# A change to a kernel

A Trainium2 kernel in Tile for eight cores. Each change is traced through the code before it is run; then its result is given, and at the end why.

## The inputs

From the reference program:

~~~python
D_MODEL = 1024
BATCH = 1
SEQ = 512
DEPTH = 2
N_MIXERS = 2
D_FF = ((8 * D_MODEL // 3 + 127) // 128) * 128
HALF_STEP = 0.5
RMS_EPS = 1e-6
MASK_VALUE = -1e30
NSA_HEAD_DIM = 64
NSA_HEADS = D_MODEL // NSA_HEAD_DIM
NSA_KV_HEADS = NSA_HEADS // 4
NSA_GROUP = NSA_HEADS // NSA_KV_HEADS
CMP_BLOCK = 32
CMP_STRIDE = 16
CMP_HIDDEN = NSA_HEAD_DIM
SEL_BLOCK = 64
N_SELECT = 16
WINDOW = 512
Q_BLOCK = 32
FORCED_SCORE = 1e4
NSA_IN = NSA_HEADS * NSA_HEAD_DIM + 6 * NSA_KV_HEADS * NSA_HEAD_DIM + 3 * NSA_HEADS
RWKV_HEAD_DIM = 64
RWKV_HEADS = D_MODEL // RWKV_HEAD_DIM
DECAY_LORA = max(32, int(round(1.8 * D_MODEL ** 0.5 / 32)) * 32)
AAA_LORA = max(32, int(round(1.8 * D_MODEL ** 0.5 / 32)) * 32)
GATE_LORA = max(32, int(round(0.6 * D_MODEL ** 0.8 / 32)) * 32)
GN_EPS = 64e-5
RWKV_IN = 3 * D_MODEL + DECAY_LORA + AAA_LORA + GATE_LORA
kernel_name = 'hybrid_nsa_rwkv7_macaron_sandwich'
_first_inputs = setup_float32
_narrow_inputs = setup_float32
~~~

The reference program's inputs, by name, type and shape, before any split over the cores:

~~~text
x: bfloat16 [1, 512, 1024]
ffn1_norm_pre: bfloat16 [2, 1024]
ffn1_w_gu: bfloat16 [2, 1024, 5632]
ffn1_w_down: bfloat16 [2, 2816, 1024]
ffn1_norm_post: bfloat16 [2, 1024]
mix_norm_pre: bfloat16 [2, 1024]
nsa_w_in: bfloat16 [1, 1024, 2608]
nsa_pe_k: bfloat16 [1, 32, 64]
nsa_w_ck1: bfloat16 [1, 32, 64, 64]
nsa_w_ck2: bfloat16 [1, 64, 64]
nsa_pe_v: bfloat16 [1, 32, 64]
nsa_w_cv1: bfloat16 [1, 32, 64, 64]
nsa_w_cv2: bfloat16 [1, 64, 64]
nsa_w_out: bfloat16 [1, 1024, 1024]
rwkv_mu: bfloat16 [1, 6, 1024]
rwkv_w_in: bfloat16 [1, 1024, 3360]
rwkv_w0: bfloat16 [1, 1024]
rwkv_w_w2: bfloat16 [1, 64, 1024]
rwkv_a0: bfloat16 [1, 1024]
rwkv_w_a2: bfloat16 [1, 64, 1024]
rwkv_w_g2: bfloat16 [1, 160, 1024]
rwkv_k_k: bfloat16 [1, 1024]
rwkv_k_a: bfloat16 [1, 1024]
rwkv_r_k: bfloat16 [1, 16, 64]
rwkv_gn_w: bfloat16 [1, 1024]
rwkv_gn_b: bfloat16 [1, 1024]
rwkv_w_out: bfloat16 [1, 1024, 1024]
mix_norm_post: bfloat16 [2, 1024]
ffn2_norm_pre: bfloat16 [2, 1024]
ffn2_w_gu: bfloat16 [2, 1024, 5632]
ffn2_w_down: bfloat16 [2, 2816, 1024]
ffn2_norm_post: bfloat16 [2, 1024]
~~~

## The kernel

This version passes the check below. Parts that the changes do not touch are left out, as marked.

~~~python
import math
import ml_dtypes
import numpy as np
import concourse.bass as bass
import concourse.tile as tile
from concourse import mybir
ACT = mybir.ActivationFunctionType
ALU = mybir.AluOpType
AX = mybir.AxisListType
BF = mybir.dt.bfloat16
F32 = mybir.dt.float32
NEG = -1e30
S = 512
HT = 128
NCH = S // HT
J = HT // 8
NP = HT // 128
FS = 352
MT = [(0, 128), (128, 128), (256, 96)]
# ... lines 20 to 22 left out
def input_shard_spec():
    eight = ("core_a", "core_b", "hbm")
    return {
# ... lines 26 to 34 left out
        "rwkv_gn_b": (None, eight),
        "rwkv_r_k": (None, eight, None),
        "rwkv_w_w2": (None, None, eight),
# ... lines 38 to 43 stand in the diff
    eye = np.eye(128, dtype=np.float32)
    head = np.kron(np.eye(2), np.ones((64, 64)))
    i = np.arange(128)
# ... lines 47 to 61 left out
    parts = [
# ... lines 63 to 65 left out
        ("m_su", both(low.T)), ("m_iu", both(low.T + np.eye(64))), ("eye64", both(np.eye(64))),
# ... lines 67 to 73 left out
    big = _bf(np.concatenate([a for _, a in parts], 1))
    first = _bf(np.concatenate([eye, np.ones((128, 128)) / 1024.0], 1))
# ... lines 76 to 87 left out
    for c in range(8):
        for h in range(2):
            s = np.float32(2.0 ** (-8.0 * (2 * c + h + 1) / 16))
            rest = s
            for j in range(3):
                b = np.float32(_bf(rest))
# ... lines 94 to 112 stand in the diff
    big_d = nc.inline_tensor(big_np, name="c_big")
    first_d = nc.inline_tensor(first_np, name="c_first")
    kaug_d = nc.inline_tensor(kaug_np, name="c_kaug")
# ... lines 116 to 119 left out
    V, A, T = nc.vector, nc.scalar, nc.tensor
    from contextlib import ExitStack
    with ExitStack() as es:
        pool = es.enter_context(tc.sbuf_pool(name="keep", bufs=1))
        work = es.enter_context(tc.sbuf_pool(name="work", bufs=2))
        psum = es.enter_context(tc.psum_pool(name="psum", bufs=1))
        def keep(name, shape, dt=BF):
            return pool.tile(shape, dt, name=name)
        def wk(tag, shape, dt=BF, bufs=2):
            return work.tile(shape, dt, name=tag, tag=tag, bufs=bufs)
        def ps(shape, dt=F32):
            return psum.tile(shape, dt, name="ps", tag="ps", bufs=6)
        def px(shape, dt=F32):
# ... lines 133 to 138 stand in the diff
        xa = [wr2[:].rearrange("p k f -> p (k f)")[:, 1024 * t:1024 * t + 1024] for t in range(4)]
        for t in range(4):
            ld(out=xa[t], in_=ins["x"][0, 128 * t:128 * t + 128, :])
        first = keep("first", [128, 256])
        grow = keep("grow", [12, 1024])
        nc.scalar.dma_start(out=first[:], in_=first_d[:, :])
        GI = {}
        gains = ["ffn1_norm_pre", "ffn1_norm_post", "mix_norm_pre", "mix_norm_post", "ffn2_norm_pre", "ffn2_norm_post"]
        for n, k in enumerate(gains):
# ... lines 148 to 151 left out
        queue = []
        gates = []
        def paced(inst):
            if gates:
                tc.add_manual_dep(inst.ins, gates[-1].name,
                                  mybir.DependencyInfo(mybir.DependencyClass.Sync, mybir.DependencyReason.DATA),
                                  reason="paced load")
        def load_gu(l, w, half):
            if half == 0:
                wgu[l, w] = pool.tile([128, 8, 2 * FS], BF, name=f"wgu{l}{w}", tag=f"wgu{w}", bufs=1)
            src = ins[f"ffn{w}_w_gu"][l]
            paced(ld(out=wgu[l, w][:, :, half * FS:(half + 1) * FS],
                     in_=src[:, bass.ds(pid * FS + half * 2816, FS)].rearrange("(k p) f -> p k f", p=128)))
        def load_dn(l, w):
            wdn[l, w] = pool.tile([128, 3, 1024], BF, name=f"wdn{l}{w}", tag=f"wdn{w}", bufs=1)
# ... lines 167 to 169 left out
        def queue_ffn(l, w):
            queue.append(lambda: load_gu(l, w, 0))
            queue.append(lambda: load_gu(l, w, 1))
            queue.append(lambda: load_dn(l, w))
# ... lines 174 to 178 left out
        for c in range(NCH):
            ld(out=xs[J * c:J * c + J, :], in_=ins["x"][0, bass.ds(pid * J + c * HT, J), :])
# ... lines 181 to 185 left out
        ident = first[:, 0:128]
        mean1024 = first[:, 128:256]
# ... lines 188 to 192 left out
        for j, base in enumerate([1536, 2048, 1024, 1280, 1792, 2304]):
# ... lines 194 to 211 left out
        qaug = [keep(f"qaug{c}", [73, 2, HT]) for c in range(NCH)]
        for c in range(NCH):
            ld(out=qaug[c][64:73, :, :],
               in_=qrows_d[bass.ds(pid * 9, 9), :].rearrange("r (h q) -> r h q", h=2))
        wno = keep("wno", [128, 1024])
        ld(out=wno[:], in_=ins["nsa_w_out"][0])
        queue_ffn(0, 2)
# ... lines 219 to 222 left out
        wg2 = keep("wg2", [128, 2, 128])
        rrow = keep("rrow", [7, 128])
        RI = {}
        for n, k in enumerate(["rwkv_w0", "rwkv_a0", "rwkv_k_k", "rwkv_k_a", "rwkv_gn_w", "rwkv_gn_b", "rwkv_r_k"]):
            RI[k] = n
        wro = keep("wro", [128, 1024])
# ... lines 229 to 238 left out
        def load_rest():
            paced(ld(out=wl2[0:64, :], in_=ins["rwkv_w_w2"][0]))
            paced(ld(out=wl2[64:128, :], in_=ins["rwkv_w_a2"][0]))
# ... lines 242 to 251 stand in the diff
        NSEM = 2 * NCH * 6
        cc = es.enter_context(tc.collective(
            replica_groups=GR, shared_outs=[t[:] for t in agb + a2d], sems=NSEM))
# ... lines 255 to 258 left out
        def bc_tok(g):
            return g.unsqueeze(2).to_broadcast([128, 8, J])
        def v3(t):
            return t.rearrange("p (d j) -> p d j", j=J)
        gt = keep("gt", [128, 8, 18], F32)
        pg = px([128, 8, 2], BF)
# ... lines 265 to 267 left out
        hres = [None] * NCH
        uc = keep("uc", [128, 8, S + 1])
        def first_norm(t):
            sq = wk("x_sq", [128, 1024], BF, bufs=1)
            ss = wk("x_ss", [128, 1], F32, bufs=4)
            A.activation(sq[:], xa[t], ACT.Square, accum_out=ss[:])
            A.activation(ss[:], ss[:], ACT.Ln, bias=RMS_EPS, scale=1.0 / 1024)
# ... lines 275 to 280 stand in the diff
                ks = slice(4 * half, 4 * half + 4)
                for d in range(4 * half, 4 * half + 4):
# ... lines 283 to 288 stand in the diff
                T.transpose(pt[:, d, :], xs[:, 128 * d:128 * d + 128], ident[0:64, 0:64])
            for c in range(NCH):
                h = wk(f"h{c}", [128, HT], F32)
                V.tensor_copy(v3(h[:]), pt[:, :, J * c:J * c + J])
                hres[c] = h
            pgr = px([128, 8, 12], BF)
# ... lines 295 to 301 left out
        ghalf = keep("ghalf", [128, 8, 4], F32)
        def gain(k, l):
            if k.startswith("ffn") and k.endswith("post"):
# ... lines 305 to 313 stand in the diff
            ln = wk("ln" + tag, [128, J], F32)
            A.activation(ln[:], pm[:], ACT.Ln, bias=RMS_EPS)
            rs = wk("rs" + tag, [128, J], F32)
            A.activation(rs[:], ln[:], ACT.Exp, scale=-0.5)
            return rs[:].unsqueeze(1).to_broadcast([128, 8, J])
# ... lines 319 to 327 stand in the diff
        def a2a_send(c, src):
            sem = next_sem()
            inc = cc.remote_dma_broadcast_einops(a2d[c][:], src[:], remote_sem=sem, rearrange="R p S f -> S p R f")
            cc.wait_inc(sem, inc, acquire=[a2d[c][:]])
        def reduce_and_norm(c, gpost):
            acc = px([128, HT])
            for r in range(8):
# ... lines 335 to 343 stand in the diff
            V.tensor_tensor(h[:], t[:], hres[c][:], op=ALU.add)
            hres[c] = h
        def final_send(c):
            hb = wk(f"hb{c}", [128, HT], BF, bufs=1)
            G = HT // 128
# ... lines 349 to 369 stand in the diff
            if evac_i[0] % 2:
                if scale is None:
                    A.copy(o, i)
                else:
                    A.mul(o, i, scale)
            else:
                if scale is None:
                    V.tensor_copy(o, i)
                else:
                    V.tensor_scalar(o, i, scale, None, op0=ALU.mult)
        def project_out(c, pieces):
# ... lines 381 to 396 stand in the diff
            hT = wk("hT", [128, 3, HT])
            for m, (o, sz) in enumerate(MT):
# ... lines 399 to 405 stand in the diff
                V.tensor_scalar(e[:sz], e[:sz], 1e18, None, op0=ALU.min)
                q = wk("ffl", [128, HT], F32, bufs=3)
                A.activation(q[:sz], e[:sz], ACT.Ln, bias=1.0)
                s = wk("ffs", [128, HT], BF, bufs=3)
                A.activation(s[:sz], q[:sz], ACT.Exp, scale=-1.0)
# ... lines 411 to 418 stand in the diff
        vsel = [keep(f"vsel{b}", [128, 4, 65]) for b in range(2)]
        ngate = keep("gates", [128, 4, 6], F32)
        pbias = keep("pbias", [128, 2], F32)
        validf = keep("validf", [128, 2], F32)
        def nsa_prepare():
            for c in range(NCH):
                nc.gpsimd.memset(vcmps[c][:, 64:65], 1.0)
            for b in range(2):
                nc.gpsimd.memset(vsel[b][:, :, 64:65], 1.0)
            V.tensor_copy(validf[:], con("valid"))
            pp = px([128, 32], BF)
            T.transpose(pp[:], per[:], ident[0:32, 0:32])
            pet = keep("pet", [128, 32])
            V.tensor_copy(pet[:], pp[:])
            pb = px([128, 1])
            for i in range(32):
                T.matmul(pb[:], wck[:, i, :], pet[:, i:i + 1], start=i == 0, stop=i == 31)
            V.tensor_copy(pbias[:, 0:1], pb[:])
            V.tensor_scalar(pbias[:, 1:2], pb[:], -1.0, None, op0=ALU.mult)
        def nsa(c):
            q = qaug[c]
            lo = c * HT
            def proj(col, dst):
                for k in range(8):
                    T.matmul(dst, wn[:, k, col:col + 128], uview(c, k), start=k == 0, stop=k == 7)
            pq = ps([128, HT])
            proj(0, pq[:])
            A.mul(q[0:64, 0, :], pq[0:64, :], 0.125)
            V.tensor_scalar(q[0:64, 1, :], pq[64:128, :], 0.125, None, op0=ALU.mult)
            pk = ps([128, HT])
            proj(128, pk[:])
            A.copy(kaug[1][0:64, lo:lo + HT], pk[0:64, :])
            V.tensor_copy(kaug[2][0:64, lo:lo + HT], pk[64:128, :])
# ... lines 452 to 457 stand in the diff
            for k in range(8):
                T.matmul(pv[:], uc[:, k, 1 + lo:1 + lo + HT], wn[:, k, 384:518], start=k == 0, stop=k == 7)
            evac(vsel[0][:, c, 0:64], pv[:, 0:64])
            evac(vsel[1][:, c, 0:64], pv[:, 64:128])
            ge = wk("ge", [128, 6], F32)
# ... lines 463 to 468 stand in the diff
            ph = ps([128, 16])
            for i in range(32):
                st = 16 * n0 + i
                T.matmul(ph[:, 0:nn], wck[:, i, :], kcvc[:, st:st + 16 * (nn - 1) + 1:16], start=i == 0, stop=i == 31)
            ce = wk("ce", [128, 16], F32)
            A.activation(ce[:, 0:nn], ph[:, 0:nn], ACT.Exp, scale=-1.0, bias=pbias[:, 1:2])
# ... lines 475 to 486 stand in the diff
            for h in range(2):
                T.matmul(p0[:, h, 0:n1], q[:, h, :], kaug[0][:, 0:n1], start=True, stop=False)
                T.matmul(p0[:, h, 0:n1], ident, con("mc")[:, 32 * c:32 * c + n1], start=False, stop=True)
            V.tensor_reduce(nm[:, :, 0:1], p0[:, :, 0:n1], AX.X, ALU.max, negate=True)
            per = max(1, 2 * (256 // nk)) if nk <= 256 else 1
            hb = [(h, b) for h in range(2) for b in (1, 2)]
            for g in range(0, 4, per):
                p1 = ps([128, per, nk])
                for i, (h, b) in enumerate(hb[g:g + per]):
                    T.matmul(p1[:, i, :], q[:, h, :], kaug[b][:, 0:nk], start=True, stop=False)
                    T.matmul(p1[:, i, nk - 128:nk], ident, con("tri_qk"), start=False, stop=True)
                if per == 4:
                    V.tensor_reduce(nm[:, :, 1:3], p1[:].rearrange("p (h b) k -> p h b k", h=2), AX.X, ALU.max, negate=True)
# ... lines 500 to 509 stand in the diff
                     con("mct")[0:32, lo:lo + HT].unsqueeze(1).to_broadcast([32, 2, HT]), start=False, stop=True)
            pcb = wk("pcb", [32, 2, HT])
            A.activation(pcb[0:n1], pc0[0:n1], ACT.Exp)
            prob = []
            for kb in range(c + 1):
                p2 = ps([128, 2, 2, HT])
                for b in (1, 2):
                    T.matmul(p2[:, b - 1], kaug[b][:, 128 * kb:128 * kb + 128], q[:], start=True, stop=kb < c)
                    if kb == c:
                        T.matmul(p2[:, b - 1], ident, con("tri_kq").unsqueeze(1).to_broadcast([128, 2, 128]),
                                 start=False, stop=True)
# ... lines 521 to 526 stand in the diff
                for b in range(2):
                    for kb in range(c + 1):
                        T.matmul(po[:, h, 1 + b, :], prob[kb][:, b, h, :], vsel[b][:, kb, :], start=kb == 0, stop=kb == c)
# ... lines 530 to 533 left out
                V.tensor_tensor(sc[:, :, 0], sc[:, :, 0], validf[:], op=ALU.mult)
            og = wk("og", [128, 2, 3, 64])
            V.tensor_tensor(og[:], po[:, :, :, 0:64], sc[:].unsqueeze(3).to_broadcast([128, 2, 3, 64]), op=ALU.mult)
# ... lines 537 to 547 stand in the diff
            pg2 = px([128, 8, 18], BF)
            nc.gpsimd.memset(uc[:, :, 0:1], 0.0)
            for d in range(8):
                T.transpose(pg2[:, d, 0:6], mu[:, 128 * d:128 * d + 128], ident[0:6, 0:6])
            V.tensor_copy(gt[:, :, 12:18], pg2[:, :, 0:6])
            cols = [(0, 128, 0), (128, 128, 1), (256, 128, 2), (384, 64, 3), (448, 64, 4), (512, 160, 5)]
            mub = keep("mub", [128, 8, 6])
# ... lines 555 to 563 stand in the diff
            V.tensor_copy(rv[:, 0:7], pr[:])
            V.tensor_scalar(rv[:, 7:8], rv[:, 0:1], -1.0, None, op0=ALU.mult)
            V.tensor_scalar(rv[:, 8:9], rv[:, 1:2], -1.0, None, op0=ALU.mult)
            V.tensor_scalar(rv[:, 9:10], rv[:, 3:4], -1.0, 1.0, op0=ALU.mult, op1=ALU.add)
            s32 = wk("s32", [128, 64], F32)
            sb = wk("sb", [128, 64], BF, bufs=6)
            nc.gpsimd.memset(s32[:], 0.0)
            nc.gpsimd.memset(sb[:], 0.0)
            Sst[0] = (s32, sb)
        def rwkv(c):
            lo = c * HT
# ... lines 575 to 580 stand in the diff
                    T.matmul(dst, wr2[:, k, o:o + w], uc[:, k, lo:lo + HT], start=False, stop=k == 7)
            def f32(n, bufs=2):
                return wk("rw_" + n, [128, HT], F32, bufs=bufs)
            def b16(n, bufs=2):
                return wk("rw_" + n, [128, HT], BF, bufs=bufs)
            def sigmoid(dst, src, e, l, scale=1.0, bias=None, mul=1.0, rows=slice(0, 128)):
                if bias is None:
# ... lines 588 to 593 left out
            pwa = ps([128, HT])
            proj(384, 128, pwa[:])
            e0, l0 = f32("e", 2), f32("l", 2)
            th = b16("th")
            sigmoid(th[0:64], pwa[0:64, :], e0, l0, scale=2.0, mul=2.0, rows=slice(0, 64))
            V.tensor_scalar(th[0:64], th[0:64], -1.0, None, op0=ALU.add)
            V.tensor_copy(th[64:128], pwa[64:128, :])
            pkk = ps([128, HT])
            proj(128, 128, pkk[:])
            k32 = f32("k32")
# ... lines 604 to 609 stand in the diff
            V.tensor_scalar(ssm[:], pss[:], 1e-24, None, op0=ALU.max)
            A.activation(ssm[:], ssm[:], ACT.Ln, scale=float(2 ** 20))
            rn = f32("rn")
            A.activation(rn[:], ssm[:], ACT.Exp, scale=-0.5, bias=10 * LN2)
            pw = ps([128, HT])
            T.matmul(pw[:], wl2[0:64, :], th[0:64], start=True, stop=True)
            pa = ps([128, HT])
            T.matmul(pa[:], wl2[64:128, :], th[64:128], start=True, stop=True)
            lw = f32("lw")
            e1, l1 = f32("e", 2), f32("l", 2)
            sigmoid(lw[:], pw[:], e1, l1, bias=rv[:, 7:8], mul=math.exp(-0.5))
# ... lines 621 to 634 stand in the diff
            proj(640, 32, pg2[:])
            gh = wk("rw_gh", [128, 2, HT], BF, bufs=2)
            e3, l3 = f32("e", 2), f32("l", 2)
# ... lines 638 to 648 stand in the diff
            V.tensor_scalar(km[:], a32[:], col("rwkv_k_a"), rv[:, 9:10], op0=ALU.mult, op1=ALU.add)
            V.tensor_tensor(km[:], km[:], k32[:], op=ALU.mult)
            cum = f32("cum")
            V.tensor_tensor_scan(cum[:], con("scan"), lw[:], 0.0, op0=ALU.mult, op1=ALU.add)
# ... lines 653 to 659 left out
            aT, bT, kT, rT = b16("aT"), b16("bT"), b16("kT"), b16("rT")
            V.tensor_tensor(aT[:], kk[:], pm[:], op=ALU.mult)
            ka = f32("e", 2)
            V.tensor_tensor(ka[:], kk[:], a32[:], op=ALU.mult)
            V.tensor_tensor(bT[:], ka[:], Pi[:], op=ALU.mult)
            V.tensor_tensor(kT[:], km[:], Pi[:], op=ALU.mult)
# ... lines 666 to 671 stand in the diff
            V.tensor_tensor(bon[:], pbn[:], vT[:], op=ALU.mult)
            ptk = ps([128, NP, 4, 128], BF)
            for pr in range(NP):
                for j, x in enumerate((aT, bT, kT, vT)):
                    T.transpose(ptk[:, pr, j, :], x[:, 128 * pr:128 * pr + 128], ident)
# ... lines 677 to 682 stand in the diff
                return x[hs(h), 128 * pr + 64 * p:128 * pr + 64 * p + 64]
            def outer(x, y):
                banks = [ps([128, NP, 64]) for _ in range(2)]
                for pr, p, h in combos:
                    T.matmul(banks[h][hs(p), pr, :], chan(x, pr, p, h), chan(y, pr, p, h), start=True, stop=True)
                return banks
# ... lines 689 to 692 left out
            def masked(banks, n, mask):
                o = wk("rw_" + n, [128, NP, 2, 64])
                for h in range(2):
                    V.tensor_tensor(o[:, :, h, :], banks[h][:], con(mask).unsqueeze(1).to_broadcast([128, NP, 64]), op=ALU.mult)
                return o
            def by_parity():
                return [ps([128, NP, 64]) for _ in range(2)]
            def pview(t):
                return t[:].rearrange("q (r p t) -> q r p t", r=NP, p=2)
            def prod(x, y, width=64):
                pmat = ps([128, NP, 2, width])
                for pr, p, h in combos:
                    T.matmul(pmat[hs(p), pr, h, :], x[hs(p), pr, h, :], y[hs(p), pr, h, :], start=True, stop=True)
                return pmat
            def mat(n, pmat, eng):
                o = wk("rw_" + n, [128, NP, 2, 64])
                if eng == "a":
                    A.copy(m4(o), m4(pmat))
                else:
                    V.tensor_copy(m4(o), m4(pmat))
                return o
            def plus(n, pmat, z):
                o = wk("rw_" + n, [128, NP, 2, 64])
                V.tensor_tensor(m4(o), m4(pmat), m4(z), op=ALU.add)
                return o
            pT = outer(aT, bT)
            Td = masked(pT, "Td", "m_td")
            To = masked(pT, "To", "m_to")
# ... lines 721 to 753 stand in the diff
            rp = b16("rp")
            for p in range(2):
                V.tensor_tensor(pview(rp)[:, :, p, :], prp[p][:], pview(rT)[:, :, p, :], op=ALU.add)
            pnt = by_parity()
            for pr, p, h in combos:
                T.matmul(pnt[p][hs(h), pr, :], Rn[hs(p), pr, h, 0:64], tok[hs(p), pr, 1, hs(h)], start=True, stop=True)
            G = b16("G")
            for p in range(2):
                A.copy(pview(G)[:, :, p, :], pnt[p][:])
            phh = by_parity()
            for pr, p, h in combos:
                T.matmul(phh[p][hs(h), pr, :], tok[hs(p), pr, 2, hs(h)], tok[hs(p), pr, 3, hs(h)], start=True, stop=False)
                T.matmul(phh[p][hs(h), pr, :], tok[hs(p), pr, 1, hs(h)], Rn[hs(p), pr, h, 64:128], start=False, stop=True)
# ... lines 767 to 772 stand in the diff
                pl = P[:, 64 * n + 63:64 * n + 64]
                states.append(sb)
                x = wk("rw_x", [128, 64], F32)
                V.scalar_tensor_tensor(x[:], s32[:], pl, HP[:, 64 * n:64 * n + 64], op0=ALU.mult, op1=ALU.add)
                pst = ps([128, 64])
                for h in range(2):
                    T.matmul(pst[hs(h), :], G[hs(h), 64 * n:64 * n + 64], sb[hs(h), :], start=True, stop=True)
                nb = wk("sb", [128, 64], BF, bufs=6)
                V.scalar_tensor_tensor(nb[:], pst[:], pl, x[:], op0=ALU.mult, op1=ALU.add)
# ... lines 782 to 805 stand in the diff
            A.activation(lv[:], pvr[:], ACT.Ln, bias=GN_EPS)
            A.activation(lv[:], lv[:], ACT.Exp, scale=-0.5)
            V.tensor_tensor(lv[:], lv[:], yc[:], op=ALU.mult)
# ... lines 809 to 847 stand in the diff
~~~

## The check

Each version is built for the chip and then run in the instruction-level simulator with its race detector on. The run must end, and the outputs must be finite and agree with the reference within bounds. A version can fail by a data race, a semaphore race, a deadlock, NaN or inf, wrong values, a read of memory that it has not written, or a refusal by the build. The simulator fills memory that was never written with NaN and refuses most reads of bytes that still belong to an earlier tile. Tile gives a tile its slot at its first write; tiles of one tag take their slots in the order in which the code first writes them, while other ready work may be reordered; a deadlock over slots is found when the kernel is built.

## Change 1, to the kernel above

~~~diff
--- before.py
+++ after.py
@@ -38,6 +38,7 @@
         "rwkv_w_a2": (None, None, eight),
         "rwkv_w_g2": (None, None, eight),
     }
+LIMIT = [2, 2, 2, 2, 2, 2]
 def _bf(a):
     return np.ascontiguousarray(np.asarray(a, np.float32).astype(ml_dtypes.bfloat16))
 def _constants():
@@ -94,19 +95,6 @@
                 qrows[c, 3 + 2 * j: 5 + 2 * j, h] = b
                 rest = np.float32(rest - b)
     return big, off, first, kaug, _bf(qrows.reshape(72, 2 * HT))
-def plan():
-    work = [4.9, 6.5, 4.9, 4.9, 11.0, 4.9]
-    latency = [7.5, 16.0, 7.5, 7.5, 22.0, 7.5]
-    start, norm, out = {}, {}, []
-    for n in range(6):
-        for c in range(NCH):
-            t = start[n, c - 1] + work[n] if c else (start[n - 1, NCH - 1] + 0.5 * work[n - 1] if n else 0.0)
-            if n:
-                t = max(t, norm[n - 1, c] + 2.0)
-            start[n, c] = t
-            norm[n, c] = t + latency[n] + 6.0
-            out.append((n, c, t, t + latency[n], norm[n, c]))
-    return out
 def kernel(tc: tile.TileContext, ins: dict, outs: list) -> None:
     nc = tc.nc
     big_np, off, first_np, kaug_np, qrows_np = _constants()
@@ -133,6 +121,9 @@
             return psum.tile(shape, dt, name="px", tag="px", bufs=2)
         A.preload_act_table_set("natural_log_exp_and_others")
         ld = nc.sync.dma_start
+        tasks, clock, srcs, ready_flags, done_states = [], [0.0], {}, set(), []
+        def add_task(gen, ready, prio, done):
+            tasks.append([ready, prio, gen, done])
         xs = keep("xs", [64, 1024])
         RW = 3 * 128 + 288
         wr2 = keep("wr2", [128, 8, RW])
@@ -242,10 +233,9 @@
             paced(ld(out=wg2[:, 0, :], in_=ins["rwkv_w_g2"][0, 0:128, :]))
             paced(ld(out=wg2[0:32, 1, :], in_=ins["rwkv_w_g2"][0, 128:160, :]))
             paced(ld(out=wro[:], in_=ins["rwkv_w_out"][0]))
-            rwkv_prepare()
+            add_task(rwkv_prepare(), 20.0, (0, 0), lambda: ready_flags.add("rwkv"))
+        queue_ffn(1, 1)
         queue += [load_rkv, load_lora, load_rest]
-        queue_ffn(1, 1)
-        queue += [None] * 3
         queue_ffn(1, 2)
         agb = [keep(f"agb{c}", [128, 8, 8 * J]) for c in range(NCH)]
         a2d = [keep(f"a2d{c}", [128, 8, 8 * J]) for c in range(NCH)]
@@ -275,6 +265,7 @@
             A.activation(ss[:], ss[:], ACT.Exp, scale=-0.5)
             dg = wk("x_d", [128, 128], BF)
             V.tensor_scalar(dg[:], ident, ss[:], None, op0=ALU.mult)
+            yield 0.0, 0.8
             g = gt[:, :, GI["ffn1_norm_pre", 0]]
             for half in range(2):
                 pu = ps([128, 4, 128])
@@ -283,6 +274,7 @@
                     T.matmul(pu[:, d % 4, :], xa[t][:, 128 * d:128 * d + 128], dg[:], start=True, stop=True)
                 V.tensor_tensor(uc[:, ks, 1 + 128 * t:129 + 128 * t], pu[:],
                                 g[:, ks].unsqueeze(2).to_broadcast([128, 4, 128]), op=ALU.mult)
+            yield 1.2, 0.5
         def own_x():
             pt = px([128, 8, 64], BF)
             for d in range(8):
@@ -305,9 +297,7 @@
                 w = 0 if k.startswith("ffn1") else 1
                 return ghalf[:, :, 2 * w + l]
             return gt[:, :, GI[k, l]]
-        def rstd_of(x, tag):
-            sq = wk("sq" + tag, [128, HT], BF, bufs=1)
-            A.activation(sq[:], x, ACT.Square)
+        def rstd_of(sq, tag):
             pm = px([128, J])
             for d in range(8):
                 T.matmul(pm[:], mean1024, sq[:, J * d:J * d + J], start=d == 0, stop=d == 7)
@@ -319,9 +309,13 @@
         def prenorm_send(c, g):
             hg = wk(f"hg{c}", [128, HT], F32, bufs=1)
             V.tensor_tensor(v3(hg[:]), v3(hres[c][:]), bc_tok(g), op=ALU.mult)
-            rs = rstd_of(hres[c][:], f"b{c}")
+            sq = wk(f"sqb{c}", [128, HT], BF, bufs=1)
+            A.activation(sq[:], hres[c][:], ACT.Square)
+            yield 0.2, 1.6
+            rs = rstd_of(sq, f"b{c}")
             u = wk(f"u{c}", [128, HT])
             V.tensor_tensor(v3(u[:]), v3(hg[:]), rs, op=ALU.mult)
+            yield 0.2, 0.9
             sem = next_sem()
             inc = cc.remote_dma_broadcast_einops(agb[c][:], u[:], remote_sem=sem, repeat="R p f -> S p R f")
             cc.wait_inc(sem, inc, acquire=[agb[c][:]])
@@ -335,9 +329,12 @@
                 mm = T.matmul(acc[:], ident, a2d[c][:, r, :], start=r == 0, stop=r == 7)
                 if r == 0:
                     gates.append(mm.ins)
+            sq = wk(f"sqa{c}", [128, HT], BF, bufs=1)
+            A.activation(sq[:], acc[:], ACT.Square)
             sg = wk(f"sg{c}", [128, HT], F32, bufs=1)
             V.tensor_tensor(v3(sg[:]), v3(acc[:]), bc_tok(gpost), op=ALU.mult)
-            rs = rstd_of(acc[:], f"a{c}")
+            yield 0.55, 0.5
+            rs = rstd_of(sq, f"a{c}")
             t = wk(f"hg{c}", [128, HT], F32, bufs=1)
             V.tensor_tensor(v3(t[:]), v3(sg[:]), rs, op=ALU.mult)
             h = wk(f"h{c}", [128, HT], F32)
@@ -349,21 +346,22 @@
             for g in range(G):
                 V.tensor_copy(hb[:, 128 * g:128 * g + 128].rearrange("p (j q) -> p q j", j=J),
                               hres[c][:].rearrange("p (q g j) -> p g q j", g=G, j=J)[:, g])
+            yield 0.0, 1.6
             pf = px([128, HT], BF)
             for g in range(G):
                 T.transpose(pf[:, 128 * g:128 * g + 128], hb[:, 128 * g:128 * g + 128], ident)
             fo = wk(f"fo{c}", [128, HT], BF, bufs=1)
             V.tensor_copy(fo[:], pf[:])
+            yield 0.1, 0.4
             sem = next_sem()
             inc = cc.remote_dma_broadcast_einops(agb[c][:], fo[:], remote_sem=sem, repeat="R p f -> S p R f")
             cc.wait_inc(sem, inc, acquire=[agb[c][:]])
             dst = out[0, HT * c:HT * (c + 1), :].rearrange("(r j) (q e) -> (j q) r e", j=J, e=128 * G)
             nc.sync.dma_start(out=dst, in_=agb[c][:])
-        def uview(c, k):
-            if first_layer[0]:
+        def uview(c, k, first=False):
+            if first:
                 return uc[:, k, 1 + HT * c:1 + HT * (c + 1)]
             return agb[c][:, :, J * k:J * k + J]
-        first_layer = [True]
         evac_i = [0]
         def evac(o, i, scale=None):
             evac_i[0] += 1
@@ -381,16 +379,18 @@
             src = wk(f"a2s{c}", [128, 8, HT], BF, bufs=1)
             sv = src[:].rearrange("p s (d j) -> p d s j", j=J)
             nb = 512 // HT
-            for pr in range(8 // nb):
-                p = ps([128, nb, HT])
-                for i in range(nb):
-                    d = nb * pr + i
-                    for n, (lhs, rhs) in enumerate(pieces(d)):
-                        T.matmul(p[:, i, :], lhs, rhs, start=n == 0, stop=n == len(pieces(d)) - 1)
-                step = 256 // HT
-                for i in range(0, nb, step):
-                    evac(sv[:, nb * pr + i:nb * pr + i + step],
-                         p[:, i:i + step, :].rearrange("p i (s j) -> p i s j", j=J))
+            ws = [pieces(d) for d in range(8)]
+            banks = [ps([128, nb, HT]) for _ in range(8 // nb)]
+            order = [range(len(ws[0]) - 1), [len(ws[0]) - 1]] if len(ws[0]) > 1 else [[0]]
+            for part in order:
+                for d in range(8):
+                    for n in part:
+                        T.matmul(banks[d // nb][:, d % nb, :], ws[d][n][0], ws[d][n][1], start=n == 0, stop=n == len(ws[0]) - 1)
+                    step = 256 // HT
+                    if part[-1] == len(ws[0]) - 1 and d % step == step - 1:
+                        i = d % nb - step + 1
+                        evac(sv[:, d - step + 1:d + 1],
+                             banks[d // nb][:, i:i + step, :].rearrange("p i (s j) -> p i s j", j=J))
             return src
         def ffn(l, w, c):
             W, D = wgu[l, w], wdn[l, w]
@@ -399,7 +399,7 @@
                 p = ps([128, 2, HT])
                 for half in range(2):
                     for k in range(8):
-                        T.matmul(p[:sz, half, :], W[:, k, half * FS + o:half * FS + o + sz], uview(c, k),
+                        T.matmul(p[:sz, half, :], W[:, k, half * FS + o:half * FS + o + sz], uview(c, k, l == 0 and w == 1),
                                  start=k == 0, stop=k == 7)
                 e = wk("ffe", [128, HT], BF, bufs=3)
                 A.activation(e[:sz], p[:sz, 0, :], ACT.Exp, scale=-1.0)
@@ -411,8 +411,10 @@
                 g = wk("ffg", [128, HT], BF, bufs=3)
                 V.tensor_tensor(g[:sz], p[:sz, 0, :], s[:sz], op=ALU.mult)
                 V.tensor_tensor(hT[:sz, m, :], p[:sz, 1, :], g[:sz], op=ALU.mult)
-            return project_out(c, lambda d: [(D[:sz, m, 128 * d:128 * d + 128], hT[:sz, m, :])
-                                             for m, (o, sz) in enumerate(MT)])
+                yield 1.06, 0.0 if m < 2 else 0.5
+            srcs[c] = project_out(c, lambda d: [(D[:sz, m, 128 * d:128 * d + 128], hT[:sz, m, :])
+                                                for m, (o, sz) in enumerate(MT)])
+            yield 1.8, 0.9
         kcvc = keep("kcvc", [128, S])
         hid = keep("hid", [128, 32])
         vcmps = [keep(f"vcmp{c}", [32, 65]) for c in range(NCH)]
@@ -452,6 +454,7 @@
             pc = ps([128, HT])
             proj(256, pc[:])
             evac(kcvc[:, lo:lo + HT], pc[:])
+            yield 1.6, 0.0
             V.tensor_copy(uc[:, :, 1 + lo:1 + lo + HT].rearrange("p k (r j) -> p k r j", j=J),
                           agb[c][:].rearrange("p r (k j) -> p k r j", j=J))
             pv = ps([128, 134])
@@ -463,6 +466,7 @@
             A.activation(ge[:], pv[:, 128:134], ACT.Exp, scale=-1.0)
             V.tensor_scalar(ge[:], ge[:], 1.0, None, op0=ALU.add)
             V.reciprocal(ngate[:, c, :], ge[:])
+            yield 0.6, 0.0
             vcmp = vcmps[c]
             n0, n1 = max(8 * c - 1, 0), 8 * c + 7
             nn = n1 - n0
@@ -475,12 +479,14 @@
             V.tensor_scalar(ce[:, 0:nn], ce[:, 0:nn], 1.0, None, op0=ALU.add)
             V.reciprocal(ce[:, 0:nn], ce[:, 0:nn])
             V.scalar_tensor_tensor(hid[:, n0:n1], ph[:, 0:nn], pbias[:, 0:1], ce[:, 0:nn], op0=ALU.add, op1=ALU.mult)
+            yield 0.9, 1.3
             pkc = ps([64, 16])
             T.matmul(pkc[:, 0:nn], wc2[0:64, :], hid[0:64, n0:n1], start=True, stop=True)
             V.tensor_copy(kaug[0][0:64, n0:n1], pkc[:, 0:nn])
             pvc = ps([32, 64])
             T.matmul(pvc[0:n1, :], hid[64:128, 0:n1], wc2[64:128, :], start=True, stop=True)
             V.tensor_copy(vcmp[0:n1, 0:64], pvc[0:n1, :])
+            yield 0.3, 0.4
             nm = wk("nm", [128, 2, 3])
             nk = HT * (c + 1)
             p0 = ps([128, 2, 32])
@@ -500,10 +506,12 @@
                 else:
                     h, b = hb[g]
                     V.tensor_reduce(nm[:, h, b:b + per], p1[:], AX.X, ALU.max, negate=True)
+            yield 0.2 + 4 * (0.07 + 0.0005 * nk), 0.4 + min(1.0, 0.0015 * nk)
             pn = ps([3, 2, HT], BF)
             for h in range(2):
                 T.transpose(pn[:, h, :], nm[:, h, :], ident)
             V.tensor_copy(q[64:67, :, :], pn[:])
+            yield 0.15, 0.4
             pc0 = ps([32, 2, HT])
             T.matmul(pc0[0:n1], kaug[0][:, 0:n1], q[:], start=True, stop=False)
             T.matmul(pc0[0:n1], ident[0:32, 0:n1],
@@ -521,6 +529,7 @@
                 pr = wk(f"pr{kb}", [128, 2, 2, HT])
                 A.activation(pr[:], p2[:], ACT.Exp)
                 prob.append(pr)
+            yield 0.3 + 0.27 * (c + 1), 0.8
             po = ps([128, 2, 3, 65])
             for h in range(2):
                 T.matmul(po[:, h, 0, :], pcb[0:n1, h, :], vcmp[0:n1, :], start=True, stop=True)
@@ -537,11 +546,14 @@
             o1 = wk("o1", [128, 2, 64])
             V.tensor_tensor(o1[:], og[:, :, 0, :], og[:, :, 1, :], op=ALU.add)
             V.tensor_tensor(o1[:], o1[:], og[:, :, 2, :], op=ALU.add)
+            yield 0.1 + 0.14 * (c + 1), 1.9
             pt2 = ps([128, 128], BF)
             T.transpose(pt2[:], o1[:].rearrange("p h d -> p (h d)"), ident)
             oT = wk("oT", [128, HT])
             V.tensor_copy(oT[:], pt2[:])
-            return project_out(c, lambda d: [(wno[:, 128 * d:128 * d + 128], oT[:])])
+            yield 0.1, 0.4
+            srcs[c] = project_out(c, lambda d: [(wno[:, 128 * d:128 * d + 128], oT[:])])
+            yield 0.6, 0.9
         rv = keep("rv", [128, 10], F32)
         Sst = {}
         def rwkv_prepare():
@@ -555,9 +567,11 @@
             V.tensor_copy(mub[:], pg2[:, :, 0:6])
             for o, w, j in cols:
                 for k in range(0, 8, 4):
+                    yield 0.0, 1.5
                     V.tensor_tensor(wr2[:, k:k + 4, o:o + w], wr[:, k:k + 4, o:o + w],
                                     mub[:, k:k + 4, j:j + 1].to_broadcast([128, 4, w]), op=ALU.mult)
             for k in range(8):
+                yield 0.0, 1.5
                 V.tensor_tensor(wr[:, k, :], wr[:, k, :], wr2[:, k, :], op=ALU.subtract)
             pr = px([128, 7], BF)
             T.transpose(pr[:], rrow[:], ident[0:7, 0:7])
@@ -575,6 +589,7 @@
             col = lambda k: rv[:, RI[k]:RI[k] + 1]
             V.tensor_copy(uc[:, :, 1 + lo:1 + lo + HT].rearrange("p k (r j) -> p k r j", j=J),
                           agb[c][:].rearrange("p r (k j) -> p k r j", j=J))
+            yield 0.0, 0.4
             def proj(o, w, dst):
                 for k in range(8):
                     T.matmul(dst, wr[:, k, o:o + w], uc[:, k, 1 + lo:1 + lo + HT], start=k == 0, stop=False)
@@ -604,6 +619,16 @@
             A.copy(k32[:], pkk[:])
             ksq = b16("ksq")
             A.activation(ksq[:], pkk[:], ACT.Square, scale=col("rwkv_k_k"))
+            yield 2.1, 0.0
+            prr = ps([128, HT])
+            proj(0, 128, prr[:])
+            r32 = f32("r32")
+            A.copy(r32[:], prr[:])
+            pv = ps([128, HT])
+            proj(256, 128, pv[:])
+            vT = b16("vT")
+            V.tensor_copy(vT[:], pv[:])
+            yield 2.1, 0.0
             pss = ps([128, HT])
             T.matmul(pss[:], con("bones"), ksq[:], start=True, stop=True)
             ssm = f32("ssm")
@@ -621,14 +646,7 @@
             a32 = f32("a32")
             e2, l2 = f32("e", 2), f32("l", 2)
             sigmoid(a32[:], pa[:], e2, l2, bias=rv[:, 8:9])
-            prr = ps([128, HT])
-            proj(0, 128, prr[:])
-            r32 = f32("r32")
-            A.copy(r32[:], prr[:])
-            pv = ps([128, HT])
-            proj(256, 128, pv[:])
-            vT = b16("vT")
-            V.tensor_copy(vT[:], pv[:])
+            yield 0.3, 0.0
             pg1 = ps([128, HT])
             proj(512, 128, pg1[:])
             pg2 = ps([32, HT])
@@ -638,11 +656,7 @@
             sigmoid(gh[:, 0, :], pg1[:], e3, l3)
             e4, l4 = f32("e", 2), f32("l", 2)
             sigmoid(gh[0:32, 1, :], pg2[:], e4, l4, rows=slice(0, 32))
-            pgg = ps([128, HT])
-            T.matmul(pgg[:], wg2[:, 0, :], gh[:, 0, :], start=True, stop=False)
-            T.matmul(pgg[:], wg2[0:32, 1, :], gh[0:32, 1, :], start=False, stop=True)
-            gg = b16("gg")
-            A.copy(gg[:], pgg[:])
+            yield 2.1, 0.0
             kk = f32("kk")
             V.scalar_tensor_tensor(kk[:], k32[:], col("rwkv_k_k"), rn[:], op0=ALU.mult, op1=ALU.mult)
             km = f32("km")
@@ -666,6 +680,12 @@
             V.tensor_tensor(rT[:], r32[:], P[:], op=ALU.mult)
             rkk = b16("rkk")
             V.scalar_tensor_tensor(rkk[:], r32[:], col("rwkv_r_k"), km[:], op0=ALU.mult, op1=ALU.mult)
+            yield 0.0, 3.0
+            pgg = ps([128, HT])
+            T.matmul(pgg[:], wg2[:, 0, :], gh[:, 0, :], start=True, stop=False)
+            T.matmul(pgg[:], wg2[0:32, 1, :], gh[0:32, 1, :], start=False, stop=True)
+            gg = b16("gg")
+            A.copy(gg[:], pgg[:])
             pbn = ps([128, HT])
             T.matmul(pbn[:], con("bones"), rkk[:], start=True, stop=True)
             bon = f32("bon")
@@ -677,6 +697,7 @@
             tok = wk("rw_tok", [128, NP, 4, 128])
             A.copy(tok[:, :, 0:2], ptk[:, :, 0:2])
             V.tensor_copy(tok[:, :, 2:4], ptk[:, :, 2:4])
+            yield 0.6, 0.0
             combos = [(pr, p, h) for pr in range(NP) for p in range(2) for h in range(2)]
             hs = lambda h: slice(64 * h, 64 * h + 64)
             def chan(x, pr, p, h):
@@ -721,33 +742,42 @@
             TdT = masked(outer(bT, aT), "TdT", "m_tdt")
             Z1 = wk("rw_Z1", [128, NP, 2, 64])
             V.tensor_tensor(m4(Z1), mb("eye64"), m4(TdT), op=ALU.subtract)
+            yield 0.4, 0.9
             T2 = mat("T2", prod(TdT, Td), "a")
-            T2T = mat("T2T", prod(Td, TdT), "a")
+            T2T = mat("T2T", prod(Td, TdT), "v")
+            MTm = masked(outer(kT, aT), "MT", "m_su")
+            yield 0.5, 0.5
             Z2 = plus("Z2", prod(T2, Z1), Z1)
             T4 = mat("T4", prod(T2T, T2), "a")
-            T4T = mat("T4T", prod(T2, T2T), "a")
+            T4T = mat("T4T", prod(T2, T2T), "v")
+            BTm = masked(outer(bT, rT), "BT", "m_iu")
+            yield 0.6, 0.5
+            T8 = mat("T8", prod(T4T, T4), "a")
             Z3 = plus("Z3", prod(T4, Z2), Z2)
-            T8 = mat("T8", prod(T4T, T4), "a")
+            KTm = masked(outer(kT, rT), "KT", "m_iu")
+            yield 0.5, 0.5
             Z4 = plus("Z4", prod(T8, Z3), Z3)
-            MTm = masked(outer(kT, aT), "MT", "m_su")
-            BTm = masked(outer(bT, rT), "BT", "m_iu")
-            KTm = masked(outer(kT, rT), "KT", "m_iu")
+            yield 0.2, 0.4
             E = mat("E", prod(Z4, To), "a")
-            ET = mat("ET", prod(To, Z4), "a")
-            E2T = mat("E2T", prod(E, ET), "a")
+            ET = mat("ET", prod(To, Z4), "v")
             R = wk("rw_R", [128, NP, 2, 128])
             pmv = ps([128, NP, 2, 64])
             for pr, p, h in combos:
                 T.matmul(pmv[hs(p), pr, h, :], MTm[hs(p), pr, h, :], tok[hs(p), pr, 3, hs(h)], start=True, stop=True)
             for pr in range(NP):
-                nc.gpsimd.tensor_copy(R[:, pr, :, 0:64], tok[:, pr, 0, :].rearrange("p (h d) -> p h d", h=2))
+                V.tensor_copy(R[:, pr, :, 0:64], tok[:, pr, 0, :].rearrange("p (h d) -> p h d", h=2))
             A.copy(R[:, :, :, 64:128].rearrange("p a b c -> p (a b) c"), m4(pmv))
+            yield 0.5, 0.5
+            E2T = mat("E2T", prod(E, ET), "v")
             R1 = wk("rw_R1", [128, NP, 2, 128])
             A.copy(m4(R1), m4(prod(Z4, R, 128)))
+            yield 0.5, 0.5
             R2 = wk("rw_R2", [128, NP, 2, 128])
             V.tensor_tensor(m4(R2), m4(prod(E2T, R1, 128)), m4(R1), op=ALU.add)
+            yield 0.25, 0.45
             Rn = wk("rw_Rn", [128, NP, 2, 128])
             V.tensor_tensor(m4(Rn), m4(prod(ET, R2, 128)), m4(R2), op=ALU.subtract)
+            yield 0.25, 0.45
             prp = by_parity()
             for pr, p, h in combos:
                 T.matmul(prp[p][hs(h), pr, :], Rn[hs(p), pr, h, 0:64], BTm[hs(p), pr, h, :], start=True, stop=True)
@@ -767,6 +797,16 @@
             HP = f32("ssm")
             for n in range(2 * NP):
                 V.tensor_scalar(HP[:, 64 * n:64 * n + 64], phh[n % 2][:, n // 2, :], P[:, 64 * n + 63:64 * n + 64], None, op0=ALU.mult)
+            py = by_parity()
+            for pr, p, h in combos:
+                T.matmul(py[p][hs(h), pr, :], tok[hs(p), pr, 3, hs(h)], KTm[hs(p), pr, h, :], start=True, stop=False)
+                T.matmul(py[p][hs(h), pr, :], Rn[hs(p), pr, h, 64:128], BTm[hs(p), pr, h, :], start=False, stop=True)
+            y0 = f32("a32")
+            for p in range(2):
+                A.copy(pview(y0)[:, :, p, :], py[p][:])
+            yield 0.8, 0.6
+            while len(done_states) < c:
+                yield 0.0, 0.5
             s32, sb = Sst[0]
             states = []
             for n in range(2 * NP):
@@ -782,24 +822,22 @@
                 ns = wk("s32", [128, 64], F32)
                 V.scalar_tensor_tensor(ns[:], pst[:], pl, x[:], op0=ALU.mult, op1=ALU.add)
                 s32, sb = ns, nb
+                yield 0.1, 0.5
             Sst[0] = (s32, sb)
-            py, py2 = by_parity(), ps([128, HT])
-            for pr, p, h in combos:
-                T.matmul(py[p][hs(h), pr, :], tok[hs(p), pr, 3, hs(h)], KTm[hs(p), pr, h, :], start=True, stop=False)
-                T.matmul(py[p][hs(h), pr, :], Rn[hs(p), pr, h, 64:128], BTm[hs(p), pr, h, :], start=False, stop=True)
-            y0 = f32("a32")
-            for p in range(2):
-                A.copy(pview(y0)[:, :, p, :], py[p][:])
+            done_states.append(c)
+            py2 = ps([128, HT])
             for pr, p, h in combos:
                 T.matmul(chan(py2, pr, p, h), states[2 * pr + p][hs(h), :], chan(rp, pr, p, h), start=True, stop=True)
             yb = b16("yb")
             V.tensor_tensor(yb[:], py2[:], y0[:], op=ALU.add)
+            yield 0.2, 0.4
             pmn = ps([128, HT])
             T.matmul(pmn[:], con("bmean"), yb[:], start=True, stop=True)
             yc = b16("yc")
             V.tensor_tensor(yc[:], yb[:], pmn[:], op=ALU.subtract)
             ysq = b16("ysq")
             A.activation(ysq[:], yc[:], ACT.Square)
+            yield 0.1, 0.7
             pvr = ps([128, HT])
             T.matmul(pvr[:], con("bmean"), ysq[:], start=True, stop=True)
             lv = f32("rn")
@@ -809,39 +847,70 @@
             V.scalar_tensor_tensor(lv[:], lv[:], col("rwkv_gn_w"), bon[:], op0=ALU.mult, op1=ALU.add)
             z = b16("z")
             V.scalar_tensor_tensor(z[:], lv[:], col("rwkv_gn_b"), gg[:], op0=ALU.add, op1=ALU.mult)
-            return project_out(c, lambda d: [(wro[:, 128 * d:128 * d + 128], z[:])])
-        for t in range(4):
-            first_norm(t)
+            yield 0.1, 1.7
+            srcs[c] = project_out(c, lambda d: [(wro[:, 128 * d:128 * d + 128], z[:])])
+            yield 0.6, 0.9
         steps = []
         for l in range(2):
             steps.append((lambda c, l=l: ffn(l, 1, c), ("ffn1_norm_post", l), ("mix_norm_pre", l)))
             steps.append((nsa if l == 0 else rwkv, ("mix_norm_post", l), ("ffn2_norm_pre", l)))
             steps.append((lambda c, l=l: ffn(l, 2, c), ("ffn2_norm_post", l),
                           ("ffn1_norm_pre", 1) if l == 0 else None))
-        events = []
-        for n, c, t_fn, t_send, t_norm in plan():
-            events += [(t_fn, 0, n, c), (t_send, 1, n, c), (t_norm, 2, n, c)]
-        srcs = {}
-        for _, kind, n, c in sorted(events):
-            fn, gp, gn = steps[n]
-            if kind == 0:
-                first_layer[0] = n == 0
-                if c == 0:
-                    if n == 1:
-                        nsa_prepare()
-                srcs[n, c] = fn(c)
-                if n == 0 and c == 0:
+        def compute(n, c):
+            if n == 0:
+                yield from first_norm(c)
+                if c == 1:
                     own_x()
-            elif kind == 1:
-                a2a_send(c, srcs.pop((n, c)))
+            pop_loads(max(0, len(queue) - [12, 12, 9, 6, 3, 0][n]))
+            if n == 1 and c == 0:
+                nsa_prepare()
+                yield 1.0, 0.0
+            if n == 4:
+                while "rwkv" not in ready_flags:
+                    yield 0.0, 0.5
+            yield from steps[n][0](c)
+        def norms(n, c):
+            _, gp, gn = steps[n]
+            yield from reduce_and_norm(c, gain(*gp))
+            if gn is None:
+                yield from final_send(c)
             else:
-                with tc.high_priority():
-                    reduce_and_norm(c, gain(*gp))
-                    if gn is None:
-                        final_send(c)
-                    else:
-                        prenorm_send(c, gain(*gn))
-                if queue:
-                    load = queue.pop(0)
-                    if load is not None:
-                        load()
+                yield from prenorm_send(c, gain(*gn))
+        def after_norm(n, c):
+            if len(queue) > 3 or (queue and n >= 2 and c >= NCH - 2 or n > 2):
+                pop_loads(1)
+            if n < 5:
+                waiting[n + 1].append((c, clock[0] + 2.0))
+                admit(n + 1)
+        def pop_loads(count):
+            for _ in range(min(count, len(queue))):
+                queue.pop(0)()
+        def after_compute(n, c):
+            a2a_send(c, srcs.pop(c))
+            add_task(norms(n, c), clock[0] + 2.0, (-1, n, c), lambda: after_norm(n, c))
+            running[n] -= 1
+            admit(n)
+        def admit(n):
+            while waiting[n] and running[n] < LIMIT[n]:
+                c, ready = waiting[n].pop(0)
+                running[n] += 1
+                add_task(compute(n, c), ready, (n, c, 0), lambda c=c: after_compute(n, c))
+        waiting = [[] for _ in range(6)]
+        running = [0] * 6
+        with tc.manual_schedule(engines={mybir.EngineType.PE, mybir.EngineType.Activation, mybir.EngineType.DVE,
+                                         mybir.EngineType.Pool}):
+            waiting[0] = [(c, 0.0) for c in range(NCH)]
+            admit(0)
+            while tasks:
+                now = [x for x in tasks if x[0] <= clock[0]]
+                if not now:
+                    clock[0] = min(x[0] for x in tasks)
+                    continue
+                x = min(now, key=lambda x: x[1])
+                try:
+                    w, lat = next(x[2])
+                    clock[0] += w
+                    x[0] = clock[0] + lat
+                except StopIteration:
+                    tasks.remove(x)
+                    x[3]()
~~~

### Trace

1. The hunks in order.
 - `LIMIT` is added and `plan()` removed: Python only.
 - `tasks, clock, srcs, ready_flags, done_states` and `add_task`: Python only.
 - `load_rest` queues `rwkv_prepare` as a task, and the load queue is reordered (tags `wgu1`, `wgu2`).
 - The hunks at `first_norm`, `prenorm_send`, `reduce_and_norm` and `final_send` gain yields. The square moves out of `rstd_of` (tags `sqa`, `sqb`, PSUM tag `px`).
 - `uview` takes `first`.
 - `project_out` has two `ps` banks open together and a split loop order.
 - `ffn`: yields with `hT` live.
 - `nsa`: yields with `nm`, `pcb`, `pr{kb}`, `o1` and `oT` live.
 - `rwkv_prepare` and `rwkv`: yields, moved projections, `pgg` and `py`, copies moved between engines, and the `done_states` gate.
 - Driver: `compute`, `norms`, `admit` and a priority loop inside `tc.manual_schedule`.

2. Loads. The queue holds 3 (ffn 0,2) + 3 (ffn 1,1) + 3 (`rkv`, `lora`, `rest`) + 3 (ffn 1,2) = 12. `pop_loads(max(0, len(queue) - [12, 12, 9, 6, 3, 0][n]))` leaves at most 9 at n=2, so `wgu[0,2]` exists before its first use. At n=3 at most 6 remain, at n=4 at most 3, at n=5 none. Every weight name is therefore set before its reader. This closes at the `pop_loads` line.

3. Norms. Is a PSUM tile held over a yield? `acc` is read by the `Square` and by `sg`, both before `yield 0.55, 0.5`. `pm` is allocated in `rstd_of` after it and has no yield inside. In `final_send`, `pf` is copied to `fo` before its yield. `sqa{c}` and `sqb{c}` replace the tiles formerly made inside `rstd_of` under the same tags and shape. Closed.

4. `hres` must exist before `V.tensor_tensor(h[:], t[:], hres[c][:], ...)`. `own_x()` runs in the c=1 task after its `first_norm`. Chunk 0 runs its three ffn parts and waits 0.5, which lets chunk 1 finish `first_norm`. Chunk 0 then projects and waits 0.9, in which chunk 1 resumes into `own_x`. The chunk 0 norm is ready 2.0 later still. Closed by those delays.

5. `uview`: n=0 passes `l == 0 and w == 1`, True, and reads `uc`, filled by `first_norm(c)` in the same task. All other steps read `agb[c]`. Closed.

6. `project_out`, by hand for an ffn. HT = 128, so `nb = 512 // HT` = 4 and `banks` holds two tiles of [128, 4, 128] F32. That is 4 × 128 × 4 = 2048 bytes per partition, exactly one PSUM bank each. `ws[0]` has three pieces (MT has three entries), so `order = [range(2), [2]]`.
 Part one, bank 0:
 - d=0: n=0 with `start=n == 0` True, then n=1 adding. Columns 0 to 127 hold m0+m1 and their bits are set.
 - d=1: n=0, start True, into columns 128 to 255 of the same bank, then n=1.
 - d=2 and d=3: the same into columns 256 to 383 and 384 to 511.
 Part two: d=0, n=2, start False, into columns 0 to 127, and so on.

7. Question: does d=0 still accumulate in part two? The Trainium skill's PSUM page says that a first matmul clears the written bits of the whole 2 KiB bank on the quadrants written, not only of its own columns. It adds that a second group opened in that bank makes the first group's next matmul overwrite its partial sum, without an error. Each output has 128 partitions, so all four quadrants are cleared.
 - After d=1's start, the bits of columns 0 to 127 are clear.
 - After d=3's start and its n=1, only columns 384 to 511 have bits set.
 - Part two, d=0 n=2: bits clear, so m2 overwrites m0+m1. This sets bits on columns 0 to 127 only.
 - d=1 and d=2: the same loss.
 - d=3: bits set, so m0+m1+m2 is right.
 Bank 1 repeats it for d=4 to 7, with only d=7 right. So six of the eight 128-channel groups hold only the third piece, the 96-row contraction at m=2, in place of 352 rows.

8. Could order rescue it? Matmuls on the tensor engine start and complete in program order by the Trainium skill's tensor-engine page, and `project_out` contains no yield, so no other step comes between. The replaced code finished all `n` of one `d` before the next `d` started: each later start cleared bits of groups already complete, and the data stayed. The new order is what opens four groups together. The wrong numbers are finite: every column read by `evac` was written.

9. Size of the error: the bad `src` goes out through `a2a_send`, is summed over eight cores in `acc`, and then RMS-normalised and added to the residual. Normalisation rescales but cannot restore missing contractions in six of eight channel groups. It happens in n=0, 2, 3 and 5, for all chunks.

10. For `nsa` and `rwkv`, `pieces` has one entry, so `order = [[0]]`. Each group is a single start matmul and nothing accumulates later. Clearing bits leaves data alone, so these calls are right.

11. `hT` has two buffers and lives from m=0 to the projection. Within one n, chunk A waits 0.5 while B runs m0 for 1.06, after which A, with the lower index, projects. Two are live. A third could appear if an n=3 chunk, partly done, were preempted by two n=2 chunks arriving together: its slot would then wait on work later in the fixed order. Whether the clock meets that case depends on nsa finish times spaced by its long phases. It stays possible rather than shown.

12. `nsa` chunk order. Chunk 1 reads `kaug[0][:, 0:n1]`, including chunk 0's columns, written after the 1.3 wait. In that wait chunk 1 only gets its 1.6 projection, then chunk 0 goes first by priority `(n, c, 0)`. Chunk 0 stays ahead at the later waits because chunk 1 must pass the earlier phases. PSUM tiles close before each yield: `ph` at `hid`, `p1` at `nm`, `p2` at `pr`, `po` at `og`.

13. `rwkv`. `pwa`, `pkk`, `prr` and `pv` are consumed before their yields. `HP = f32("ssm")` and `y0 = f32("a32")` come after that chunk's earlier tiles of those tags are dead, so each of the two running chunks holds one slot. `while len(done_states) < c` keeps the state order, and chunk c-1 is admitted earlier. `sb` has six buffers for two chunks' states. One weak place is the two chunks polling `ready_flags` every 0.5 with different phase: chunk 1 could read column `lo` of `uc` before chunk 0's copy if it led by more than 0.4. That too would give finite wrong values, not certain. The copy into `R` moved from Pool to Vector is SBUF to SBUF and legal.

14. Weighing. The bank-wide clear in `project_out` follows from the printed loop on every schedule and is met in the first ffn chunk of every core. The third `hT` and the poll phase are only possible, though a slot deadlock would be met earlier, at build. Nothing printed produces NaN or an unordered access. The forecast is a run that ends with finite outputs that miss the reference, because interleaved start and non-start matmuls in one bank discard the first two ffn pieces for six of eight groups.

Verdict before the run: it gives wrong values (chance of passing: 6 in 100).

### Result

The version deadlocked.

~~~text
concourse.bass_interp.DeadlockException: Deadlock detected!
Tile hT_2582 (needed by I-2609, InstTensorTensor from kernel.py::413) is waiting for a slot of tag 'hT' (without tag= or offset=, a tile's tag is its name) of pool 'work' (bufs=2); all of that tag's slots are held by hT_2372, hT_2540.
If the tiles on a line above must be live at the same time, raise bufs= for their tag or give some of them another tag.
Core 0, ins I-2624, InstTensorTensor from kernel.py::339 deadlocked waiting for instruction I-2609, InstTensorTensor from kernel.py::413 to start in instruction I-2624
Core 0, ins I-2626, InstTensorTensor from kernel.py::341 deadlocked waiting for instruction I-2624, InstTensorTensor from kernel.py::339 to complete in instruction I-2626
Core 0, ins I-2628, InstTensorTensor from kernel.py::311 deadlocked waiting for instruction I-2626, InstTensorTensor from kernel.py::341 to complete in instruction I-2628
Core 0, ins I-2628, InstTensorTensor from kernel.py::311 deadlocked waiting for instruction I-2624, InstTensorTensor from kernel.py::339 to start in instruction I-2628
Core 0, ins I-2630, InstActivation from kernel.py::313 deadlocked waiting for instruction I-2626, InstTensorTensor from kernel.py::341 to complete in instruction I-2630
Core 0, ins I-2649, InstActivation from kernel.py::405 deadlocked waiting for instruction I-2630, InstActivation from kernel.py::313 to start in instruction I-2649
Core 0, ins I-2650, InstTensorScalarPtr from kernel.py::406 deadlocked waiting for instruction I-2649, InstActivation from kernel.py::405 to complete in instruction I-2650
Core 0, ins I-2650, InstTensorScalarPtr from kernel.py::406 deadlocked waiting for instruction I-2628, InstTensorTensor from kernel.py::311 to start in instruction I-2650
Core 0, ins I-2652, InstActivation from kernel.py::408 deadlocked waiting for instruction I-2650, InstTensorScalarPtr from kernel.py::406 to complete in instruction I-2652
Core 0, ins I-2652, InstActivation from concourse/kernels
~~~

## Trying a fix

Step 11 found it: `hT_2582` wants a third slot of tag `hT` (bufs=2) while `hT_2372` and `hT_2540` hold both. Four chunks can each hold one, so four slots are needed. Step 7's separate fault, the repeated bank-wide `start`, needs one start per bank.

~~~diff
--- before.py
+++ after.py
@@ -386,5 +386,5 @@
                 for d in range(8):
                     for n in part:
-                        T.matmul(banks[d // nb][:, d % nb, :], ws[d][n][0], ws[d][n][1], start=n == 0, stop=n == len(ws[0]) - 1)
+                        T.matmul(banks[d // nb][:, d % nb, :], ws[d][n][0], ws[d][n][1], start=n == 0 and d % nb == 0, stop=n == len(ws[0]) - 1)
                     step = 256 // HT
                     if part[-1] == len(ws[0]) - 1 and d % step == step - 1:
@@ -395,5 +395,5 @@
         def ffn(l, w, c):
             W, D = wgu[l, w], wdn[l, w]
-            hT = wk("hT", [128, 3, HT])
+            hT = wk("hT", [128, 3, HT], bufs=4)
             for m, (o, sz) in enumerate(MT):
                 p = ps([128, 2, HT])
~~~

Each of the four chunks is in one step at a time, so four `hT` slots always suffice; they add 1536 bytes per partition. With `start` only at d=0 and d=4, the other groups find clear bits, overwrite once, then accumulate. Remaining risks are SBUF space, the polling order in `rwkv`, and some fault behind this deadlock in later steps. These look smaller than the two faults closed. Chance of passing: 77 in 100.

The patched version stopped with an error in the simulator.

~~~text
concourse.bass_interp.WorkerFailure: Worker process crashed during simulation: 1 (exit code 1), 2 (exit code 1), 3 (exit code 1), 4 (exit code 1), 5 (exit code 1), 6 (exit code 1), 7 (exit code 1), 8 (exit code 1)
Worker 1 raised RuntimeError: I-433: start=False matmul into ps_414 outside an open accumulation group in that PSUM bank (none started, already stopped, or the data belongs to another group): missing start=True?
(The other workers' errors are in this exception's `raised`, and on stderr.)
~~~

### A second try, on top of the first

The slot deadlock is gone; the first patch fell short on the second fault. I-433 is a `start=False` matmul into `ps_414` outside an open group. Counting from the two `banks` tiles, 414 and 415, the sixteen matmuls of the first part are I-416 to I-431, I-432 is d=0 with n=2, and I-433 is d=1 with n=2. I-432 carries `stop`, because `stop=n == len(ws[0]) - 1` ends a group for every d. With one start per bank the four columns groups are one group, already stopped there. A repair needs one stop too, at the last piece of d=3 and d=7. Both `evac` calls of a bank then belong after that stop, so that none reads an open group.

~~~diff
--- before.py
+++ after.py
@@ -386,10 +386,12 @@
                 for d in range(8):
                     for n in part:
-                        T.matmul(banks[d // nb][:, d % nb, :], ws[d][n][0], ws[d][n][1], start=n == 0 and d % nb == 0, stop=n == len(ws[0]) - 1)
+                        T.matmul(banks[d // nb][:, d % nb, :], ws[d][n][0], ws[d][n][1], start=n == 0 and d % nb == 0,
+                                 stop=n == len(ws[0]) - 1 and d % nb == nb - 1)
                     step = 256 // HT
-                    if part[-1] == len(ws[0]) - 1 and d % step == step - 1:
-                        i = d % nb - step + 1
-                        evac(sv[:, d - step + 1:d + 1],
-                             banks[d // nb][:, i:i + step, :].rearrange("p i (s j) -> p i s j", j=J))
+                    if part[-1] == len(ws[0]) - 1 and d % nb == nb - 1:
+                        for i in range(0, nb, step):
+                            b = d - nb + 1 + i
+                            evac(sv[:, b:b + step],
+                                 banks[d // nb][:, i:i + step, :].rearrange("p i (s j) -> p i s j", j=J))
             return src
         def ffn(l, w, c):
~~~

Each bank now has one start, twelve matmuls for an ffn or four otherwise, and one stop; the first write to each other column group meets clear bits and overwrites. The run already accepted such writes before I-433. Both halves are read after the stop, over the same columns as before. What remains is a fault in later steps, such as the `rwkv` polling order, which neither run has reached. Chance of passing: 80 in 100.

The patched version passed the check.

The run confirms the patched version under the check, not on a chip, which was not tried. It cures both faults and keeps the yields and the split loop. No run tested whether each bank's first `evac` has to wait for the stop, nor whether three `hT` slots would do: try 1's "four slots are needed" is only a bound, and the message shows a third tile that asks for a slot.

## Why change 1 failed

A tile that lives across yields needs a slot for each holder that the schedule admits. `LIMIT` caps each step at two, but n=2 and n=3 are `ffn` steps that can overlap, and they share tag `hT`. The message does not name the steps of its three tiles, but one step admits only two chunks, so they come from more than one. Inside `tc.manual_schedule` the order of the four engines is the written one, so the third tile's first write waits for readers that are written after it. Before the change `ffn` ran to its projection without a yield.

The second rule is the check's: in this kernel a matmul with `start=False` must fall in an open group of its bank, so these interleaved column groups, which share one start, need one stop, at the last piece. The Trainium skill's PSUM page gives the chip's side: a start clears the written bits of the whole bank on the quadrants written, here all four, while a stop has no observable effect. The single start therefore cures a value fault, and with it the single stop satisfies the check. The replaced loop finished one `d` before starting the next, so no later start could harm it.

On a chip. The build stops while the instructions are being ordered, so no program exists and nothing reaches a chip.

The trace in hindsight. Step 11 reached the place and left it: "It stays possible rather than shown". The bound was in the printed code: `LIMIT = [2, 2, 2, 2, 2, 2]` applies per step, and `admit(n + 1)` lets n=3 begin while n=2 runs. The step also asked for too much: two n=3 chunks holding `hT` and one n=2 chunk arriving already make three. The clock was not advanced by hand, although every `yield` cost is printed.

Step 4 has its order wrong for the same reason: both first chunks wake at 0.8, chunk 1 writes the rest of its `first_norm` before chunk 0's first ffn part, and it reaches `own_x()` in chunk 0's 0.5 wait, not after chunk 0's projection. Its conclusion that `hres` is set in time still holds.

Step 14 ranked the value fault above the slot deadlock, while admitting that the deadlock would be met earlier, at build. The fault of steps 6 to 9 agrees with the skill page, but the wrong values were never seen in a run: the failing version did not get that far, and try 1 already had the single start. What try 1 met was a group closed too early by its own stops. Steps 6 to 9 follow the starts and leave the stops out, which is enough for the chip's values but not for the check.

The polling doubt of step 13 concerns lines that the patched version leaves as they are, and it passed, so the doubt did not come true there.

To carry over. When yields are put between a tile's first write and its last reader, count its possible holders over all steps that may overlap, not per step, and compare that with `bufs` before weighing faults that only a run can show. When matmul groups in one bank are interleaved, place the stop as carefully as the start.
